# Start-up of the memory key/value projection: order of sums of squares, weight splits and PE waits

A Trainium2 kernel in raw Bass, reviewed for correctness before it was run.

## The reference

~~~python
import jax, jax.numpy as jnp
from jax import lax
import numpy as np
D_MODEL = 1024
BATCH = 1
SEQ = 256
DEPTH = 2
N_MIXERS = 2
MIX_WIDTH = D_MODEL
MEM_TOKENS = 256
MEM_HEADS = 4
MEM_WIDTH = MIX_WIDTH // 4
MEM_HEAD_DIM = MEM_WIDTH // MEM_HEADS
MAIN_WIDTH = MIX_WIDTH - MEM_WIDTH
ML_HEADS = 4
ML_HEAD_DIM = MAIN_WIDTH // ML_HEADS
ML_CHUNK = 64
CONV_WIDTH = 4
MLA_HEADS = 6
MLA_NOPE = 128
MLA_ROPE = 64
MLA_QK = MLA_NOPE + MLA_ROPE
MLA_V = MAIN_WIDTH // MLA_HEADS
Q_LORA = 384
KV_LORA = 128
ROPE_THETA = 10000.0
Q_BLOCK = 128
D_FF = 3584
N_EXPERTS = 8
TOP_K = 2
EPS = 1e-6
ML_IN = 4 * MAIN_WIDTH + 2 * ML_HEADS + MEM_WIDTH
MLA_IN = Q_LORA + KV_LORA + MLA_ROPE + MEM_WIDTH
kernel_name = "hybrid_mlstm_mla_memory_moe"
def split_cols(t, sizes):
    idx = np.cumsum(sizes)[:-1].tolist()
    return jnp.split(t, idx, axis=-1)
def rms_norm(x, g):
    xf = x.astype(jnp.float32)
    y = xf * lax.rsqrt(jnp.mean(xf * xf, axis=-1, keepdims=True) + EPS)
    return (y * g.astype(jnp.float32)).astype(x.dtype)
def swiglu(x, w_gate, w_up, w_down):
    return (jax.nn.silu(x @ w_gate) * (x @ w_up)) @ w_down
def causal_depthwise_conv(u, w):
    C = u.shape[-1]
    return lax.conv_general_dilated(
        u, w[:, None, :].astype(u.dtype), window_strides=(1,),
        padding=[(w.shape[0] - 1, 0)], dimension_numbers=('NWC', 'WIO', 'NWC'),
        feature_group_count=C)
def rope_tail(t, positions):
    half = MLA_ROPE // 2
    inv_freq = ROPE_THETA ** (-jnp.arange(half, dtype=jnp.float32) / half)
    ang = positions.astype(jnp.float32)[..., None] * inv_freq
    cos = jnp.cos(ang)[:, :, None, :]
    sin = jnp.sin(ang)[:, :, None, :]
    t_pass, t_rot = t[..., :-MLA_ROPE], t[..., -MLA_ROPE:]
    x1 = t_rot[..., :half].astype(jnp.float32)
    x2 = t_rot[..., half:].astype(jnp.float32)
    rot = jnp.concatenate([x1 * cos - x2 * sin, x2 * cos + x1 * sin], axis=-1).astype(t.dtype)
    return jnp.concatenate([t_pass, rot], axis=-1)
def memory_attention(mq, mem_k, mem_v, q_gain, k_gain):
    B, S, _ = mq.shape
    q = rms_norm(mq.reshape(B, S, MEM_HEADS, MEM_HEAD_DIM), q_gain)
    k = rms_norm(mem_k, k_gain)
    s = jnp.einsum('bshd,bmhd->bhsm', q, k).astype(jnp.float32) * MEM_HEAD_DIM ** -0.5
    p = jax.nn.softmax(s, axis=-1).astype(mem_v.dtype)
    return jnp.einsum('bhsm,bmhd->bshd', p, mem_v).reshape(B, S, MEM_WIDTH)
def mlstm_chunkwise(q, k, v, i_pre, log_f):
    B, S, H, Dh = q.shape
    L = ML_CHUNK
    NC = S // L
    f32 = jnp.float32
    def chunks(t):
        t = t.astype(f32).reshape((B, NC, L, H) + t.shape[3:])
        return jnp.moveaxis(t, (1, 3), (0, 2))
    xs = (chunks(q), chunks(k) * Dh ** -0.5, chunks(v), chunks(i_pre), chunks(log_f))
    causal = jnp.tril(jnp.ones((L, L), dtype=bool))
    def step(carry, inp):
        C, n, m = carry
        qc, kc, vc, ig, lf = inp
        b = jnp.cumsum(lf, axis=-1)
        log_d = jnp.where(causal, b[..., :, None] - b[..., None, :] + ig[..., None, :], -jnp.inf)
        inter = b + m[..., None]
        m_row = jnp.maximum(inter, jnp.max(log_d, axis=-1))
        d = jnp.exp(log_d - m_row[..., None])
        s_inter = jnp.exp(inter - m_row)
        qk = jnp.einsum('bhld,bhsd->bhls', qc, kc) * d
        num = jnp.einsum('bhls,bhsd->bhld', qk, vc) + s_inter[..., None] * jnp.einsum('bhvk,bhlk->bhlv', C, qc)
        den = jnp.sum(qk, axis=-1) + s_inter * jnp.einsum('bhk,bhlk->bhl', n, qc)
        h = num / jnp.maximum(jnp.abs(den), jnp.exp(-m_row))[..., None]
        b_last = b[..., -1]
        g = b_last[..., None] - b + ig
        m_new = jnp.maximum(b_last + m, jnp.max(g, axis=-1))
        w = jnp.exp(g - m_new[..., None])
        decay = jnp.exp(b_last + m - m_new)
        C_new = decay[..., None, None] * C + jnp.einsum('bhs,bhsv,bhsk->bhvk', w, vc, kc)
        n_new = decay[..., None] * n + jnp.einsum('bhs,bhsk->bhk', w, kc)
        return (C_new, n_new, m_new), h
    init = (jnp.zeros((B, H, Dh, Dh), f32), jnp.zeros((B, H, Dh), f32), jnp.zeros((B, H), f32))
    _, hs = lax.scan(step, init, xs)
    return jnp.moveaxis(hs, (0, 2), (1, 3)).reshape(B, S, H, Dh).astype(q.dtype)
def causal_block_attention(q, k, v):
    B, S, H, Dq = q.shape
    qh = q.transpose(0, 2, 1, 3)
    kh = k.transpose(0, 2, 1, 3)
    vh = v.transpose(0, 2, 1, 3)
    kpos = jnp.arange(S)
    scale = Dq ** -0.5
    def block(i):
        start = i * Q_BLOCK
        qb = lax.dynamic_slice_in_dim(qh, start, Q_BLOCK, axis=2)
        s = jnp.einsum('bhqd,bhkd->bhqk', qb, kh).astype(jnp.float32) * scale
        qpos = start + jnp.arange(Q_BLOCK)
        s = jnp.where(kpos[None, :] <= qpos[:, None], s, -jnp.inf)
        p = jax.nn.softmax(s, axis=-1).astype(vh.dtype)
        return jnp.einsum('bhqk,bhkd->bqhd', p, vh)
    out = lax.map(block, jnp.arange(S // Q_BLOCK))
    return jnp.moveaxis(out, 0, 1).reshape(B, S, H, v.shape[-1])
def mlstm_layer(xn, mem_k, mem_v, w_in, conv_w, b_i, b_f, h_norm, mq_norm, mk_norm, w_out):
    B, S, _ = xn.shape
    qk, v, o, ig, fg, mq = split_cols(xn @ w_in, [2 * MAIN_WIDTH, MAIN_WIDTH, MAIN_WIDTH, ML_HEADS, ML_HEADS, MEM_WIDTH])
    qk = jax.nn.silu(causal_depthwise_conv(qk, conv_w))
    q, k = jnp.split(qk, 2, axis=-1)
    heads = lambda t: t.reshape(B, S, ML_HEADS, ML_HEAD_DIM)
    i_pre = (ig + b_i).astype(jnp.float32)
    log_f = jax.nn.log_sigmoid((fg + b_f).astype(jnp.float32))
    h_tilde = mlstm_chunkwise(heads(q), heads(k), heads(v), i_pre, log_f)
    h = rms_norm(h_tilde, h_norm) * jax.nn.sigmoid(heads(o))
    y_mem = memory_attention(mq, mem_k, mem_v, mq_norm, mk_norm)
    return jnp.concatenate([h.reshape(B, S, MAIN_WIDTH), y_mem], axis=-1) @ w_out
def mla_layer(xn, positions, mem_k, mem_v, w_in, cq_norm, ckv_norm, w_uq, w_ukv, q_norm, k_norm, mq_norm, mk_norm, w_out):
    B, S, _ = xn.shape
    c_q, c_kv, k_r, mq = split_cols(xn @ w_in, [Q_LORA, KV_LORA, MLA_ROPE, MEM_WIDTH])
    q = (rms_norm(c_q, cq_norm) @ w_uq).reshape(B, S, MLA_HEADS, MLA_QK)
    kv = (rms_norm(c_kv, ckv_norm) @ w_ukv).reshape(B, S, MLA_HEADS, MLA_NOPE + MLA_V)
    k_nope, v = jnp.split(kv, [MLA_NOPE], axis=-1)
    k = jnp.concatenate([k_nope, jnp.broadcast_to(k_r[:, :, None, :], (B, S, MLA_HEADS, MLA_ROPE))], axis=-1)
    q = rope_tail(rms_norm(q, q_norm), positions)
    k = rope_tail(rms_norm(k, k_norm), positions)
    o = causal_block_attention(q, k, v)
    y_mem = memory_attention(mq, mem_k, mem_v, mq_norm, mk_norm)
    return jnp.concatenate([o.reshape(B, S, MAIN_WIDTH), y_mem], axis=-1) @ w_out
def moe_swiglu(xn, w_router, we_gate, we_up, we_down):
    logits = (xn @ w_router).astype(jnp.float32)
    top_v, top_i = lax.top_k(logits, TOP_K)
    top_w = jax.nn.softmax(top_v, axis=-1)
    gates = jnp.sum(jax.nn.one_hot(top_i, N_EXPERTS, dtype=jnp.float32) * top_w[..., None], axis=-2)
    y = jnp.zeros_like(xn)
    for e in range(N_EXPERTS):
        y = y + gates[..., e:e + 1].astype(xn.dtype) * swiglu(xn, we_gate[e], we_up[e], we_down[e])
    return y
def setup_inputs(seed: int = 0) -> dict:
    key = jax.random.key(seed)
    ks = iter(jax.random.split(key, 48))
    f32 = jnp.float32
    nrm = lambda shape, fan_in: jax.random.normal(next(ks), shape, f32) * fan_in ** -0.5
    gain = lambda n: 1.0 + 0.02 * jax.random.normal(next(ks), (n,), f32)
    x = jax.random.normal(next(ks), (BATCH, SEQ, D_MODEL), f32)
    mem = jax.random.normal(next(ks), (BATCH, MEM_TOKENS, D_MODEL), f32)
    offset = jax.random.randint(next(ks), (BATCH, 1), 0, 1024, dtype=jnp.int32)
    positions = offset + jnp.arange(SEQ, dtype=jnp.int32)[None, :]
    return {
        "x": x, "mem": mem, "positions": positions,
        "mem_norm": gain(D_MODEL), "w_mem_kv": nrm((D_MODEL, 2 * MEM_WIDTH), D_MODEL),
        "ln_mix0": gain(D_MODEL), "w_in0": nrm((D_MODEL, ML_IN), D_MODEL),
        "conv_w0": nrm((CONV_WIDTH, 2 * MAIN_WIDTH), CONV_WIDTH),
        "b_i0": 0.1 * jax.random.normal(next(ks), (ML_HEADS,), f32),
        "b_f0": 3.0 + 0.1 * jax.random.normal(next(ks), (ML_HEADS,), f32),
        "h_norm0": gain(ML_HEAD_DIM), "mq_norm0": gain(MEM_HEAD_DIM), "mk_norm0": gain(MEM_HEAD_DIM),
        "w_out0": nrm((MIX_WIDTH, D_MODEL), MIX_WIDTH),
        "ln_ffn0": gain(D_MODEL), "w_gate0": nrm((D_MODEL, D_FF), D_MODEL),
        "w_up0": nrm((D_MODEL, D_FF), D_MODEL), "w_down0": nrm((D_FF, D_MODEL), D_FF),
        "ln_mix1": gain(D_MODEL), "w_in1": nrm((D_MODEL, MLA_IN), D_MODEL),
        "cq_norm1": gain(Q_LORA), "ckv_norm1": gain(KV_LORA),
        "w_uq1": nrm((Q_LORA, MLA_HEADS * MLA_QK), Q_LORA),
        "w_ukv1": nrm((KV_LORA, MLA_HEADS * (MLA_NOPE + MLA_V)), KV_LORA),
        "q_norm1": gain(MLA_QK), "k_norm1": gain(MLA_QK),
        "mq_norm1": gain(MEM_HEAD_DIM), "mk_norm1": gain(MEM_HEAD_DIM),
        "w_out1": nrm((MIX_WIDTH, D_MODEL), MIX_WIDTH),
        "ln_ffn1": gain(D_MODEL), "w_router1": nrm((D_MODEL, N_EXPERTS), D_MODEL),
        "we_gate1": nrm((N_EXPERTS, D_MODEL, D_FF), D_MODEL),
        "we_up1": nrm((N_EXPERTS, D_MODEL, D_FF), D_MODEL),
        "we_down1": nrm((N_EXPERTS, D_FF, D_MODEL), D_FF),
    }
def reference(x, mem, positions, mem_norm, w_mem_kv,
              ln_mix0, w_in0, conv_w0, b_i0, b_f0, h_norm0, mq_norm0, mk_norm0, w_out0,
              ln_ffn0, w_gate0, w_up0, w_down0,
              ln_mix1, w_in1, cq_norm1, ckv_norm1, w_uq1, w_ukv1, q_norm1, k_norm1, mq_norm1, mk_norm1, w_out1,
              ln_ffn1, w_router1, we_gate1, we_up1, we_down1):
    B, M, _ = mem.shape
    mem_k, mem_v = jnp.split(rms_norm(mem, mem_norm) @ w_mem_kv, 2, axis=-1)
    mem_k = mem_k.reshape(B, M, MEM_HEADS, MEM_HEAD_DIM)
    mem_v = mem_v.reshape(B, M, MEM_HEADS, MEM_HEAD_DIM)
    h = x
    for layer in range(DEPTH):
        if layer % N_MIXERS == 0:
            h = h + mlstm_layer(rms_norm(h, ln_mix0), mem_k, mem_v, w_in0, conv_w0, b_i0, b_f0,
                                h_norm0, mq_norm0, mk_norm0, w_out0)
        else:
            h = h + mla_layer(rms_norm(h, ln_mix1), positions, mem_k, mem_v, w_in1, cq_norm1, ckv_norm1,
                              w_uq1, w_ukv1, q_norm1, k_norm1, mq_norm1, mk_norm1, w_out1)
        if layer % 2 == 0:
            h = h + swiglu(rms_norm(h, ln_ffn0), w_gate0, w_up0, w_down0)
        else:
            h = h + moe_swiglu(rms_norm(h, ln_ffn1), w_router1, we_gate1, we_up1, we_down1)
    return h
_drawn_inputs = setup_inputs
def setup_inputs(seed=0):
    import zlib
    import numpy as np
    out = dict(_drawn_inputs(seed))
    spreads = {}
    factors = {'mem_norm': 3.296,
     'b_i0': 64.0,
     'mq_norm0': 8.0,
     'mk_norm0': 4.388,
     'ln_mix1': 3.004,
     'cq_norm1': 4.691,
     'ckv_norm1': 3.122,
     'q_norm1': 2.763,
     'k_norm1': 4.873,
     'mq_norm1': 8.0,
     'mk_norm1': 8.0,
     'ln_ffn1': 4.959}
    for name, (base, spread) in spreads.items():
        noise = np.random.default_rng([zlib.crc32(name.encode()), seed]).standard_normal(out[name].shape)
        drawn = base * np.exp(spread * noise) if base else spread * noise
        out[name] = __import__('jax').numpy.asarray(drawn.astype(out[name].dtype))
    for name, factor in factors.items():
        out[name] = (out[name] * factor).astype(out[name].dtype)
    return out
~~~

## The kernel before

This version passed the check below.

Parts that the change does not touch are left out, as marked.

~~~python
from contextlib import ExitStack
import concourse.bass as bass
from concourse import mybir
F32 = mybir.dt.float32
F32R = mybir.dt.float32r
I32 = mybir.dt.int32
ALU = mybir.AluOpType
ACT = mybir.ActivationFunctionType
AX = mybir.AxisListType.X
P = 128
EPS = 1e-6
ROPE_THETA = 10000.0
NEG = -1e30
TWO_PI = (201 / 32, 2029 / 2**20, 3.0199159819e-07)
INV_2PI = 0.15915494309189535
HALF_PI = 1.5707963267948966
PI_BOUND = 3.1415925
MAGIC = 1.5 * 2**23
RSQRT_BITS = float(0x5F3759DF - 2**31)
ROOT_SCALE = (16.0 / 3.0) ** 2
RAW_SLOTS = 6
SPLIT_SLOTS = 6
CHUNK = 2048
PIECE = CHUNK // 2
# ... lines 25 to 32 left out
):
    _, S, D = x.shape
    TB = S // P
    KD = D // P
    MH = 4
    MEMW = w_mem_kv.shape[1] // 2
    MD = MEMW // MH
    MAIN = D - MEMW
    LH = b_i0.shape[0]
    LD = MAIN // LH
    QKB = 2 * MAIN // P
    QB = 384 // P
    TAPS = conv_w0.shape[0]
    NOPE = 128
    ROPE = MD
    HALF = ROPE // 2
    QKD = q_norm1.shape[0]
    AH = w_uq1.shape[1] // QKD
    VD = MAIN // AH
    QL = w_uq1.shape[0]
    NE = w_router1.shape[1]
    FF = w_gate0.shape[1]
    FC = 512
    NF = FF // FC
    FB = FC // P
    WIDE = (NF - 1) // 2
    WC = 2 * FC
    NU_MAX = 3
    UNITS = NE + NU_MAX
    HALF_SLOTS = P // 2
    RANK_OF_UNIT = (0, 1, 5, 2, 6, 3, 7, 4)
    NARROW_UNITS = (2, 4, 6)
    N_NARROW = len(NARROW_UNITS)
    assert (S, D, MD, LD, AH, QL) == (256, 1024, 64, 192, 6, 384) and FF % FC == 0 and NF % 2 == 1
    with ExitStack() as ctx:
        sem_of = {}
        def sem(name):
            if name not in sem_of:
                sem_of[name] = ctx.enter_context(nc.semaphore(name))
            return sem_of[name]
        def sb(name, shape, dt=F32, scope=ctx):
            return scope.enter_context(nc.sbuf_tensor(name, shape, dt))
        B = [ctx.enter_context(nc.psum_tensor(f"bank{i}", [P, 512], F32)) for i in range(8)]
# ... lines 76 to 108 left out
        G_QN, G_KN, G_MQ, G_MK = at, at + 1, (at + 2, at + 3), (at + 4, at + 5)
        G = {name: a for name, (a, _) in rows.items()}
# ... lines 111 to 182 left out
        x_rows = nc.dram_tensor("x_rows", [S + P, D], F32, kind="Internal").ap()
        h_rows = nc.dram_tensor("h_rows", [S + P, D], F32, kind="Internal").ap()
# ... lines 185 to 201 left out
        C_MEM = k_halves(w_mem_kv, 0, 2 * MEMW)[0]
        C_GM = k_halves(w_in0, 4 * MAIN, 2 * LH + MEMW)[0]
        C_QK = len(chunks)
        for t in range(8):
            k_halves(w_in0, t * 384, 384)
        C_V = C_QK + 8
# ... lines 208 to 210 left out
        C_FFN = len(chunks)
        FFN_CHUNKS = 6 * NF
# ... lines 213 to 217 left out
        C_UKV = C_IN1 + len(chunks)
        for t in range(3):
            add_chunk((2, 256), w_ukv1.rearrange("p (t a n) -> p t a n", t=3, a=2)[:, t])
        C_UQ = C_IN1 + len(chunks)
# ... lines 222 to 226 left out
        C_MOE = C_IN1 + len(chunks)
        sizes = {i: s for i, (s, _) in enumerate(first)} | {C_IN1 + i: s for i, (s, _) in enumerate(chunks)}
        straight = {i: v for i, (_, v) in enumerate(first)} | {C_IN1 + i: v for i, (_, v) in enumerate(chunks)}
        UP, DOWN = (KD // 2, FC), (2, D)
        WROW = (2, WC)
# ... lines 232 to 242 left out
        TERMS = ((0, 0), (0, 1), (1, 0))
        QUARTERS = ((0, 0), (0, 1), (1, 0), (1, 1))
# ... lines 245 to 251 left out
        GATE_BANKS, UP_BANKS = (0, 6), (1, 7)
        WIDE_STEP = 3 * WC // FC * 2
        SMALL = 8 + WIDE_STEP * (WIDE - 1)
        F = lambda ap: ap.bitcast(F32)
        raw_here = [sem(f"raw_here{i}") for i in range(RAW_SLOTS)]
        hi_ready, lo_ready, piece_used = sem("hi_ready"), sem("lo_ready"), sem("piece_used")
        EARLY = ("mem", "mix0")
        N_EARLY = 2 * KD
        N_ROW_DMAS = len(rows) - len(EARLY) + 2 + 4 + 1
        TILE_OUT0, TILE_IN1, TILE_OUT1 = 5, 7, 15
        TILE_UKV, TILE_UQ = TILE_IN1 + 2, TILE_IN1 + 5
        SCORE_BANK, PROB_BANK = (4, 5, 6, 7, 0, 6), (4, 5, 7, 4, 5, 4)
# ... lines 264 to 282 left out
        def _(sp):
            for t in range(TB):
                sp.dma_start(mem_rows[t], mem.rearrange("o (b p) d -> p (o b) d", p=P)[:, t, :]).then_inc(
                    sem(f"mem_here{t}"), 16)
            shape0, src0 = sizes[C_MEM], straight[C_MEM]
            for half, there in enumerate((sem("first_half_here"), raw_here[0])):
                k0, nk = pieces_of(shape0)[half]
                sp.dma_start(raw_piece(C_MEM, shape0, half), src0[:, k0:k0 + nk, :]).then_inc(there, 16)
            for t in range(TB):
                sp.dma_start(h[:, t, :], x.rearrange("o (b p) d -> p (o b) d", p=P)[:, t, :]).then_inc(
# ... lines 293 to 337 left out
            for c, src in straight.items():
                if c < C_FFN:
                    if c != C_MEM:
                        fetch(c, sizes[c], src)
                    if c == RAW_SLOTS - 1:
# ... lines 343 to 500 left out
        def _(pe):
            def mm(o, a, b, start, stop, **kw):
                return pe.matmul(o, a, b, start=start, stop=stop, skip_group_check=True, **kw)
            def transpose_rows(src, nk, bank0=0, normed=None, after=None):
                for t in range(TB):
# ... lines 506 to 509 left out
                    for k in range(0, nk, 2):
# ... lines 511 to 513 left out
                        if t == TB - 1:
                            last.then_inc(sem("xT_psum"), 1)
            def keep_busy(n, bank):
                for _ in range(n):
                    pe.transpose(B[bank][:, 0:P], ident[:, :], ident[:, :])
            tiles = [0]
            def columns(parts, n, bank, ready=None, between=None, rows_first=False, turn_order=(1, 2, 3, 4), inside=None,
# ... lines 521 to 527 left out
                for j, (c, shape, ks) in enumerate(parts):
# ... lines 529 to 532 left out
                        for tb in range(TB):
                            for half, (k0, nk) in enumerate(pieces_of(shape)):
                                w = [split_piece(x, c, shape, half) for x in wS]
                                for i, k in enumerate(ks[k0:k0 + nk]):
                                    last = product(w, i, k, tb, False, k == ks[-1])
                                if tb == TB - 1:
                                    last.then_inc(piece_used, 1)
                                    if inside and half == 0:
                                        inside()
                                elif half == 1:
                                    last.then_inc(sem("first_rows"), 1)
                        continue
                    for half, (k0, nk) in enumerate(pieces_of(shape)):
                        if ready is not None:
                            pe.wait_ge(sem("xT_ready"), ready + turn_order[ks[k0] // 2])
                        pe.wait_ge(lo_ready, 2 * c + half + 1)
                        w = [split_piece(x, c, shape, half) for x in wS]
                        for i, k in enumerate(ks[k0:k0 + nk]):
                            for tb in range(TB):
                                last = product(w, i, k, tb, seen == 0, seen == total - 1)
                            seen += 1
                        last.then_inc(piece_used, 1)
                        if behind_first and (j, half) == (0, 0):
                            behind_first()
                        if late and j == 1 and half == 0:
                            late()
            def proj(parts, n, ready=None, between=None, rows_first=False, turn_order=(1, 2, 3, 4), inside=None, late=None, behind_first=None):
                t = tiles[0]
                tiles[0] += 1
                if t >= 2:
                    pe.wait_ge(sem("tile_evacuated"), copied(t - 2))
                columns(parts, n, [tile_bank(t, tb) for tb in range(TB)], ready, between, rows_first, turn_order,
                        inside, late, behind_first=behind_first)
            def ukv(i):
                t, c = tiles[0], C_UKV + i
                tiles[0] += 1
                if i < 2:
                    pe.wait_ge(sem("tile_evacuated"), copied(t - 2))
                for half in range(2):
                    pe.wait_ge(lo_ready, 2 * c + half + 1)
                    w = [split_piece(x, c, (2, 256), half) for x in wS]
                    for tb in range(TB):
                        for a, b in TERMS:
                            last = mm(three_banks(t, tb)[:, half * 256:(half + 1) * 256],
                                      xT[a][:, 3, tb * P:(tb + 1) * P], w[b][:, 0, :], (a, b) == (0, 0), (a, b) == TERMS[-1])
                    last.then_inc(piece_used, 1)
            def uq(i):
                t = tiles[0]
                tiles[0] += 1
                pe.wait_ge(sem("tile_evacuated"), copied(t - (2 if i == 2 else 3)))
                columns([(C_UQ + i, (3, 384), range(3))], 384, [three_banks(t, tb) for tb in range(TB)])
            def full(c, n):
                return [(c, (KD // 2, n), range(0, 4)), (c + 1, (KD // 2, n), range(4, 8))]
            pe.wait_ge(sem("ident_ready"), 1)
            keep_busy(12, 6)
            for t in range(TB):
                pe.wait_ge(sem(f"mem_here{t}"), 16)
                for k in range(KD):
                    last = pe.transpose(B[k // 2][:, (k % 2) * S + t * P:(k % 2) * S + (t + 1) * P],
                                        mem_rows[t][:, k * P:(k + 1) * P], ident[:, :])
                    if t == TB - 1 and k % 2:
                        last.then_inc(sem("xT_psum"), 1)
                if t == 0:
                    pe.wait_ge(sem("early_rows_here"), 16 * len(EARLY))
                    pe.transpose(B[4][:, 0:N_EARLY], gain_rows[0:N_EARLY, :], ident[0:N_EARLY, 0:N_EARLY]).then_inc(
                        sem("gains_psum"), 1)
            keep_busy(28, 5)
            def x_turned():
                pe.wait_ge(sem("gains_ready"), 1)
                transpose_rows(lambda t, k: xr[:, t, k * P:(k + 1) * P], KD, bank0=4, normed=0)
            pe.wait_ge(sem("xT_ready"), 2)
            columns(full(C_MEM, 512), 512, B[0:2], ready=0, late=x_turned)
            pe.wait_ge(sem("xT_ready"), 6)
            proj(full(C_GM, 264), 264, ready=4)
            def rest_turned():
                pe.wait_ge(sem("rows_here"), 16 * N_ROW_DMAS)
                pe.transpose(B[2][:, 0:P], gain_rows[:, :], ident[:, :])
                pe.transpose(B[3][:, 0:TAPS * QKB], conv_rows[:, :], ident[0:TAPS * QKB, 0:TAPS * QKB]).then_inc(
                    sem("gains_psum"), 1)
            def gates_turned():
                pe.wait_ge(sem("tile_evacuated"), 1)
                for g in range(2):
                    for t in range(TB):
                        last = pe.transpose(B[6][0:LH, g * S + t * P:g * S + (t + 1) * P],
                                            gm[:, t, g * LH:(g + 1) * LH], ident[:, :])
                last.then_inc(sem("gates_psum"), 1)
                for pair in range(2):
                    for t in range(TB):
                        last = pe.transpose(B[7][:, pair * S + t * P:pair * S + (t + 1) * P],
                                            gm[:, t, 2 * LH + pair * P:2 * LH + (pair + 1) * P], ident[:, :])
                last.then_inc(sem("qmT_psum"), 1)
            def keys_turned():
                pe.wait_ge(sem("km_normed"), 1)
                for pair in range(2):
                    for t in range(TB):
                        last = pe.transpose(B[4][:, pair * S + t * P:pair * S + (t + 1) * P],
                                            km[:, t, pair * P:(pair + 1) * P], ident[:, :])
                last.then_inc(sem("kmT_psum"), 1)
            def peaks():
                pe.wait_ge(sem("gate_rows_ready"), 1)
                for g, row in enumerate((3, 5)):
                    for t in range(TB):
                        last = pe.transpose(B[5][:, (g * TB + t) * LH:(g * TB + t + 1) * LH],
                                            gr[:, row, t * P:(t + 1) * P], ident[0:LH, 0:LH])
                last.then_inc(sem("gate_cols_psum"), 1)
                for hd in range(LH):
                    last = mm(B[6 + hd // 2][:, (hd % 2) * S:(hd % 2 + 1) * S], headsel[:, hd, :], gr[:, 4, :], True, True)
                last.then_inc(sem("peak_psum"), 1)
            pe.wait_ge(sem("mem_copied"), 1)
            for t in range(4):
                if t >= 2:
                    pe.wait_ge(sem("qk_copied"), t - 1)
                if t == 1:
                    pe.wait_ge(sem("gains_ready"), 3)
                for j in range(2):
                    c = C_QK + 2 * t + j
                    for half in range(2):
                        pe.wait_ge(lo_ready, 2 * c + half + 1)
                        w = [split_piece(x, c, (4, 384), half) for x in wS]
                        for q in range(QB):
                            dst = B[2 * (t % 2) + q // 2][:, (q % 2) * S:(q % 2 + 1) * S]
                            for i in range(2):
                                k = 4 * j + 2 * half + i
                                for a, b in TERMS:
                                    last = mm(dst, w[a][:, i, q * P:(q + 1) * P], xT[b][:, k, :],
                                              start=(k == 0 and q % 2 == 0 and (a, b) == (0, 0)),
                                              stop=(k == KD - 1 and (a, b) == TERMS[-1]))
                        last.then_inc(piece_used, 1)
                        if (t, j, half) == (0, 0, 0):
                            gates_turned()
                    if (t, j) == (0, 0):
                        rest_turned()
                    if (t, j) == (1, 0):
                        keys_turned()
                    if (t, j) == (1, 1):
                        peaks()
            def mem_scores(layer, kmTs, heads=range(MH)):
# ... lines 670 to 797 left out
            for tb in range(TB):
                for j in range(4):
                    if (tb, j) == (0, 0):
                        pe.wait_ge(sem("xT_lo_pair"), 1)
                    elif j % 2 == 0 or (tb, j) == (0, 1):
                        pe.wait_ge(sem("xT_ready"), 12 + 2 * tb + j // 2 + 1)
                    last = ffn_piece(C_FFN, j, 0, tb)
                    if tb == TB - 1:
# ... lines 806 to 842 left out
            transpose_rows(lambda t, k: h[:, t, k * P:(k + 1) * P], KD, after=("rows_added", TB))
            keep_busy(10, 4)
            proj(full(C_IN1, 512), 512, ready=16)
            def c1_turned():
                pe.wait_ge(sem("tile_evacuated"), copied(TILE_IN1))
                transpose_rows(lambda t, k: c1[:, t, k * P:(k + 1) * P], 4)
            proj(full(C_IN1 + 2, 320), 320, between=c1_turned)
            pe.wait_ge(sem("xT_ready"), 22)
            ukv(0)
            ukv(1)
# ... lines 853 to 963 left out
            for t in range(TB):
# ... lines 965 to 968 left out
                last.then_inc(sem("logits_psum"), 1)
            keep_busy(8, 6)
            pe.wait_ge(sem("routed"), TB)
            mask = rt[:, 5]
# ... lines 973 to 1098 left out
            def unit(u, narrow=False, last=False):
# ... lines 1100 to 1132 left out
                pe.wait_ge(sem("y_scaled"), 2 * u + 2)
            keep_busy(6, 6)
            start_unit(0, first=True)
            for u in range(NE - 1):
# ... lines 1137 to 1141 left out
                with pe.If(n_over > j):
                    pe.wait_ge(sem("rows_kept"), TB)
                    pe.wait_ge(sem("h_added"), 4 * (j + 1))
                    start_unit(NE + j)
                    unit(NE + j, last=True)
                    if j + 1 < NU_MAX:
                        extra_unit(j + 1)
            extra_unit(0)
        @block.scalar
        def _(act):
            steps = [0]
            def step(ins):
                steps[0] += 1
                ins.then_inc(sem("act_step"), 1)
            def settle():
                act.wait_ge(sem("act_step"), steps[0])
            done = [0]
            def split_high(p, shape, more=0, lap=0):
                c, half = p // 2, p % 2
                if p == 2 * C_MEM:
                    act.wait_ge(sem("first_half_here"), 16)
                elif half == 0 or p == 2 * C_MEM + 1:
                    act.wait_ge(raw_here[c % RAW_SLOTS], 16 * (c // RAW_SLOTS + 1) + 16 * lap)
                if p >= SPLIT_SLOTS:
                    act.wait_ge(piece_used, p - SPLIT_SLOTS + 1 + 2 * more)
                act.activation(split_piece(w_hi, c, shape, half), raw_piece(c, shape, half), ACT.Copy).then_inc(hi_ready, 1)
            def splits_to(p):
                while done[0] <= p:
                    split_high(done[0], shape_of(done[0] // 2))
                    done[0] += 1
            def sumsq(rows_t, col, junk):
                return act.activation(junk, rows_t, ACT.Square, accum_out=stat[:, 0, col:col + 1])
            def norm_rows(halves_there):
                name, counts = halves_there
                for half in range(2):
                    for t in range(TB):
                        if half == 0:
                            act.wait_ge(sem(name), counts[t])
                        else:
                            rows_added[0] += 1
                            act.wait_ge(sem("rows_added"), rows_added[0])
                        r = slice(half * 512, (half + 1) * 512)
                        sumsq(h[:, t, r], 2 * t + half, xr[:, t, r]).then_inc(sem("sumsq_ready"), 1)
            rows_added = [0]
            def high_T(nk, base, gain, bank0=0, after=None, k0=0):
                for b in range(nk // 2):
                    act.wait_ge(sem("xT_psum"), base + b + 1)
                    if after is not None:
                        act.wait_ge(piece_used, after + b + 1)
                    for kk in range(2):
                        k = 2 * b + kk
                        ins = act.activation(xT_hi[:, k0 + k, :], B[bank0 + b][:, kk * S:(kk + 1) * S], ACT.Copy,
                                             scale=1.0 if gain is None else gains[:, gain + k:gain + k + 1])
                    ins.then_inc(sem("xT_hi_ready"), 1)
            def whole(c):
                act.wait_ge(piece_used, 2 * c)
            act.wait_ge(sem("pool_step"), 1)
            for name in EARLY:
                a, vec = rows[name]
                act.dma_start(gain_rows[a:a + KD, :], vec.rearrange("(k p) -> k p", p=P)).then_inc(
                    sem("early_rows_here"), 16)
            act.wait_ge(sem("ident_ready"), 1)
            act.activation(small[:, 63:64], iota[:, 0:1], ACT.Square)
            def mem_sumsq(t):
                act.wait_ge(sem(f"mem_here{t}"), 16)
                sumsq(mem_rows[t], t, flat3(qkT[:, :, :])[:, t * D:(t + 1) * D]).then_inc(sem("sumsq_ready"), 1)
            mem_sumsq(0)
            act.wait_ge(sem("gains_psum"), 1)
            act.activation(gains[:, 0:N_EARLY], B[4][:, 0:N_EARLY], ACT.Copy).then_inc(sem("gains_ready"), 1)
            act.wait_ge(sem("gains_ready"), 1)
            high_T(4, 0, G["mem"])
            splits_to(2 * C_MEM + 1)
            high_T(4, 2, G["mem"] + 4, bank0=2, k0=4)
            for t in range(TB):
                act.wait_ge(sem(f"x_here{t}"), 16)
                sumsq(h[:, t, :], TB + t, xr[:, t, :]).then_inc(sem("sumsq_ready"), 1)
            splits_to(2 * C_MEM + 2)
            mem_sumsq(1)
            splits_to(2 * C_GM + 1)
            high_T(KD, 4, G["mix0"], bank0=4, after=0)
            splits_to(2 * C_GM + 3)
            whole(C_MEM + 2)
            act.wait_ge(sem("rows_normed"), TB)
            for t in range(TB):
                act.activation(vm[:, t, :], B[t][:, MEMW:2 * MEMW], ACT.Copy, scale=stat[:, 4, t:t + 1]).then_inc(
                    sem("vm_copied"), 1)
            splits_to(2 * C_QK + 1)
            whole(C_GM + 2)
            for tb in range(TB):
                ins = act.activation(gm[:, tb, :], tile_bank(0, tb)[:, 0:264], ACT.Copy)
            ins.then_inc(sem("tile_evacuated"), 1)
            def qk_out(t):
                whole(C_QK + 2 * t + 2)
                if t >= 2:
                    act.wait_ge(sem("conv_done"), t - 1)
                for b in range(2):
                    n = min(2, QB - 2 * b)
                    act.activation(qk_in[:, t % 2, 2 * b:2 * b + n, TAPS - 1:],
                                   B[2 * (t % 2) + b][:, 0:n * S].rearrange("p (q s) -> p q s", q=n), ACT.Copy)
                for q in range(QB):
                    b = QB * t + q
                    w = (TAPS - 1) * QKB + b
                    ins = act.activation(qkT[:, b, :], B[2 * (t % 2) + q // 2][:, (q % 2) * S:(q % 2 + 1) * S], ACT.Copy,
                                         scale=convw[:, w:w + 1])
                ins.then_inc(sem("qk_copied"), 1)
            splits_to(2 * C_QK + 4)
            act.wait_ge(sem("gains_psum"), 2)
            act.activation(gains[:, N_EARLY:P], B[2][:, N_EARLY:P], ACT.Copy).then_inc(sem("gains_ready"), 1)
            act.activation(convw[:, :], B[3][:, 0:TAPS * QKB], ACT.Copy).then_inc(sem("gains_ready"), 1)
            act.wait_ge(sem("gains_ready"), 3)
            act.wait_ge(sem("gate_abs"), 1)
            step(act.activation(gr[:, 1, :], gr[:, 1, :], ACT.Exp, scale=-1.0))
            settle()
            act.activation(gr[:, 1, :], gr[:, 1, :], ACT.Ln, bias=1.0).then_inc(sem("gate_ln"), 1)
            splits_to(2 * C_QK + 6)
            qk_out(0)
            splits_to(2 * C_QK + 9)
            act.wait_ge(sem("gate_m"), 1)
            act.activation(gr[:, 5, :], gr[:, 5, :], ACT.Exp, scale=-1.0).then_inc(sem("gate_rows_ready"), 1)
            splits_to(2 * C_QK + 11)
            act.wait_ge(sem("kmT_psum"), 1)
            act.activation(kmT[:, :, :].rearrange("p a s -> p (a s)"), B[4][:, :], ACT.Copy).then_inc(sem("kmT_ready"), 1)
            qk_out(1)
            splits_to(2 * C_QK + 15)
            for hd in range(LH):
                act.wait_ge(sem("decay_exp"), hd + 1)
                act.activation(decay[:, hd, :], decay[:, hd, :], ACT.Exp, scale=-1.0).then_inc(sem("decay_ready"), 1)
            qk_out(2)
            splits_to(2 * C_V + 3)
            qk_out(3)
            splits_to(2 * C_V + 7)
            def mem_exps(layer):
                act.wait_ge(sem("mem_bias"), layer + 1)
                for hd in range(MH):
                    for t in range(TB):
                        c = t * MH + hd
                        ins = act.activation(pm(t, hd), B[hd][:, t * S:(t + 1) * S], ACT.Exp,
                                             bias=msmall[:, 1, c:c + 1], scale=msmall[:, 0, c:c + 1],
                                             accum_out=msmall[:, 2, c:c + 1])
                    ins.then_inc(sem("mem_probs"), 1)
            def mem_turned(layer, pmT):
                for hd in range(MH):
                    act.wait_ge(sem("mem_pT_psum"), MH * layer + hd + 1)
                    act.activation(pmT(hd), by_block(B[hd][:, :]), ACT.Copy).then_inc(sem("mem_pT"), 1)
# ... lines 1286 to 1602 left out
            act.wait_ge(sem("units_known"), 1)
            def extra_unit(j):
                n_over = act.value_load(unit_i[0:1, 3:4], min_val=0, max_val=NU_MAX)
                with act.If(n_over > j):
                    for i in range(4):
                        split_high(2 * C_MOE + i, UP, FFN_CHUNKS * (NE + j), NF * (NE + j))
                    gathered(NE + j)
                    act.wait_ge(sem("ys_hi"), 2 * j + 2)
                    unit(NE + j, last=True)
                    if j + 1 < NU_MAX:
                        extra_unit(j + 1)
            extra_unit(0)
        @block.vector
        def _(dve):
            steps = [0]
            def step(ins):
                steps[0] += 1
                ins.then_inc(sem("dve_step"), 1)
            def settle():
                dve.wait_ge(sem("dve_step"), steps[0])
            def chain(ins):
                step(ins)
                settle()
            done = [0]
            def split_low(p, shape, more=0):
                c, half = p // 2, p % 2
                dve.wait_ge(hi_ready, p + 1 + 2 * more)
                dve.tensor_tensor(split_piece(w_lo, c, shape, half), raw_piece(c, shape, half),
                                  F(split_piece(w_hi, c, shape, half)), ALU.subtract).then_inc(lo_ready, 1)
            def splits_to(p):
                while done[0] <= p:
                    split_low(done[0], shape_of(done[0] // 2))
                    done[0] += 1
            def variance(n, width, c0=0):
                chain(dve.tensor_scalar(stat[:, 1, c0:c0 + n], stat[:, 0, c0:c0 + n], ROOT_SCALE / width, ROOT_SCALE * EPS,
                                        ALU.mult, ALU.add))
            def rsqrt(n, c0=0):
                v, t, r = stat[:, 1, c0:c0 + n], stat[:, 2, c0:c0 + n], stat[:, 4, c0:c0 + n]
                chain(dve.tensor_scalar(r.bitcast(I32), v.bitcast(I32), -0.5, RSQRT_BITS, ALU.mult, ALU.add))
                chain(dve.tensor_tensor(t, r, r, ALU.mult))
                chain(dve.tensor_tensor(t, t, v, ALU.mult))
                chain(dve.scalar_tensor_tensor(out=t, in0=t, scalar=-10.0 / 3.0, in1=t, op0=ALU.add, op1=ALU.mult))
                chain(dve.scalar_tensor_tensor(out=r, in0=t, scalar=5.0, in1=r, op0=ALU.add, op1=ALU.mult))
                chain(dve.tensor_tensor(t, r, r, ALU.mult))
                chain(dve.scalar_tensor_tensor(out=t, in0=t, scalar=9.0 / 64.0, in1=v, op0=ALU.mult, op1=ALU.mult))
                chain(dve.scalar_tensor_tensor(out=r, in0=t, scalar=-3.0, in1=r, op0=ALU.add, op1=ALU.mult))
            sums = [2 * TB]
            def norm_rows():
                sums[0] += 2 * TB
                dve.wait_ge(sem("sumsq_ready"), sums[0])
                chain(dve.tensor_reduce(stat[:, 3, 0:TB], stat[:, 0, 0:2 * TB].rearrange("p (t a) -> p t a", t=TB), AX, ALU.add))
                chain(dve.tensor_scalar(stat[:, 1, 0:TB], stat[:, 3, 0:TB], ROOT_SCALE / D, ROOT_SCALE * EPS, ALU.mult, ALU.add))
                rsqrt(TB)
                for t in range(TB):
                    dve.tensor_scalar(xr[:, t, :], h[:, t, :], stat[:, 4, t:t + 1], None, ALU.mult).then_inc(
                        sem("rows_normed"), 1)
            def low_T(nk, base, gain, bank0=0, k0=0):
                for b in range(nk // 2):
                    dve.wait_ge(sem("xT_hi_ready"), base + b + 1)
                    for kk in range(2):
                        k = 2 * b + kk
                        ins = dve.scalar_tensor_tensor(
                            out=xT_lo[:, k0 + k, :], in0=B[bank0 + b][:, kk * S:(kk + 1) * S],
                            scalar=1.0 if gain is None else gains[:, gain + k:gain + k + 1],
                            in1=F(xT_hi[:, k0 + k, :]), op0=ALU.mult, op1=ALU.subtract)
                    ins.then_inc(sem("xT_ready"), 1)
            dve.wait_ge(sem("gains_ready"), 1)
            low_T(4, 0, G["mem"])
            splits_to(2 * C_MEM + 1)
            low_T(4, 2, G["mem"] + 4, bank0=2, k0=4)
            splits_to(2 * C_MEM + 2)
            dve.wait_ge(sem("sumsq_ready"), 2 * TB)
            variance(2 * TB, D)
            rsqrt(2 * TB)
            for t in range(TB):
                dve.tensor_scalar(xr[:, t, :], h[:, t, :], stat[:, 4, TB + t:TB + t + 1], None, ALU.mult).then_inc(
                    sem("rows_normed"), 1)
            splits_to(2 * C_GM + 1)
            low_T(KD, 4, G["mix0"], bank0=4)
            splits_to(2 * C_GM + 3)
            for t in range(TB):
                dve.wait_ge(sem("vm_copied"), t + 1)
                ins = dve.tensor_scalar(km[:, t, :], B[t][:, 0:MEMW], stat[:, 4, t:t + 1], None, ALU.mult)
            ins.then_inc(sem("mem_copied"), 1)
            splits_to(2 * C_QK + 1)
            dve.wait_ge(sem("mem_copied"), 1)
            def head_sums(src, dst, scratch):
                chain(dve.tensor_tensor(scratch, src, src, ALU.mult))
                chain(dve.tensor_reduce(dst, scratch, AX, ALU.add))
            kmv = km[:, :, :].rearrange("p t (h d) -> p (t h) d", h=MH)
            head_sums(kmv, stat[:, 0, 0:TB * MH], og[:, 0, 0:TB * MEMW].rearrange("p (n d) -> p n d", n=TB * MH))
            splits_to(2 * C_QK + 3)
            dve.wait_ge(sem("bias_here"), 16 * 3)
            dve.wait_ge(sem("gates_psum"), 1)
            step(dve.tensor_scalar(gr[:, 0, :], B[6][0:LH, 0:S], gate_bias[:, 0:1], None, ALU.add))
            chain(dve.tensor_scalar(gr[:, 2, :], B[6][0:LH, S:2 * S], gate_bias[:, 1:2], None, ALU.add))
            dve.scalar_tensor_tensor(out=gr[:, 1, :], in0=gr[:, 2, :], scalar=-1.0, in1=gr[:, 2, :], op0=ALU.mult,
                                     op1=ALU.max).then_inc(sem("gate_abs"), 1)
            step(dve.tensor_scalar(gr[:, 2, :], gr[:, 2, :], 0.0, None, ALU.min))
            dve.wait_ge(sem("qmT_psum"), 1)
            step(dve.tensor_copy(qmT[:, :, :].rearrange("p a s -> p (a s)"), B[7][:, :]))
            dve.wait_ge(sem("tile_evacuated"), 1)
            head_sums(gm[:, :, 2 * LH:].rearrange("p t (h d) -> p t h d", h=MH),
                      stat[:, 0, 8:16].rearrange("p (t h) -> p t h", t=TB),
                      og[:, 1, 0:TB * MEMW].rearrange("p (t h d) -> p t h d", t=TB, h=MH))
            splits_to(2 * C_QK + 5)
            variance(16, MD)
            rsqrt(16)
            step(dve.tensor_copy(msmall[:, 0, :], stat[:, 4, 8:16]))
            dve.tensor_tensor(kmv, kmv, stat[:, 4, 0:TB * MH].unsqueeze(2).to_broadcast([P, TB * MH, MD]),
                              ALU.mult).then_inc(sem("km_normed"), 1)
            splits_to(2 * C_QK + 7)
            dve.wait_ge(sem("gate_ln"), 1)
            settle()
            chain(dve.tensor_tensor(gr[:, 2, :], gr[:, 2, :], gr[:, 1, :], ALU.subtract))
            dve.wait_ge(sem("consts_ready"), 1)
            chain(dve.memset(gr[:, 7, :], 1.0))
            chain(dve.tensor_tensor_scan(gr[:, 6, :], gr[:, 7, :], gr[:, 2, :], 0.0, ALU.mult, ALU.add))
            chain(dve.tensor_tensor(gr[:, 3, :], gr[:, 0, :], gr[:, 6, :], ALU.subtract))
            chain(dve.tensor_tensor_scan(gr[:, 4, :], gr[:, 7, :], gr[:, 3, :], 0.0, ALU.mult, ALU.max))
            dve.tensor_tensor(gr[:, 5, :], gr[:, 6, :], gr[:, 4, :], ALU.add).then_inc(sem("gate_m"), 1)
            def conv(t, behind_tap=()):
                dve.wait_ge(sem("qk_copied"), t + 1)
                for tap in range(TAPS - 2, -1, -1):
                    if tap < TAPS - 2:
                        settle()
                    for q in range(QB):
                        b = QB * t + q
                        ins = dve.scalar_tensor_tensor(
                            out=qkT[:, b, :], in0=qk_in[:, t % 2, q, tap:tap + S],
                            scalar=convw[:, tap * QKB + b:tap * QKB + b + 1], in1=qkT[:, b, :],
                            op0=ALU.mult, op1=ALU.add)
                        if tap == 0 and q == QB - 1:
# ... lines 1736 to 1887 left out
            def low_block(t, b):
                if (t, b) != (0, 0):
                    dve.wait_ge(sem("xT_hi_ready"), 12 + 2 * t + b + 1)
                for kk in range(4):
# ... lines 1892 to 1900 left out
                    if (t, k) == (0, 1):
                        ins.then_inc(sem("xT_lo_pair"), 1)
                ins.then_inc(sem("xT_ready"), 1)
            second_half_added(0)
            low_block(0, 0)
# ... lines 1906 to 2342 left out
_INS = [
# ... lines 2344 to 2349 left out
def kernel(**inputs):
# ... lines 2351 to 2356 left out
    for name in _INS:
        a = _np.ascontiguousarray(inputs[name])
        arrays[f"in_{name}_dram"] = a
        args.append(nc.dram_tensor(f"in_{name}_dram", a.shape, _mybir.dt.from_np(a.dtype), kind="ExternalInput").ap())
    shape = tuple(inputs["x"].shape)
    args.append(nc.dram_tensor("out_0_dram", shape, _mybir.dt.float32, kind="ExternalOutput").ap())
# ... lines 2363 to 2366 left out
~~~

## The change

The change shortens the kernel's opening. ScalarE takes both memory-row sums of squares while it waits for data, and ScalarE and VectorE split the first half-chunk of `w_mem_kv` before the gains arrive. The projection of the memory tokens can then begin as soon as the first pair of transposed blocks is ready, relying on the per-piece waits inside `columns`. The PE filler is halved because less waiting remains to be covered.

~~~diff
--- before.py
+++ after.py
@@ -595,13 +595,12 @@
                 if t == 0:
                     pe.wait_ge(sem("early_rows_here"), 16 * len(EARLY))
                     pe.transpose(B[4][:, 0:N_EARLY], gain_rows[0:N_EARLY, :], ident[0:N_EARLY, 0:N_EARLY]).then_inc(
                         sem("gains_psum"), 1)
-            keep_busy(28, 5)
+            keep_busy(14, 5)
             def x_turned():
                 pe.wait_ge(sem("gains_ready"), 1)
                 transpose_rows(lambda t, k: xr[:, t, k * P:(k + 1) * P], KD, bank0=4, normed=0)
-            pe.wait_ge(sem("xT_ready"), 2)
             columns(full(C_MEM, 512), 512, B[0:2], ready=0, late=x_turned)
             pe.wait_ge(sem("xT_ready"), 6)
             proj(full(C_GM, 264), 264, ready=4)
             def rest_turned():
@@ -1204,9 +1203,11 @@
             act.activation(small[:, 63:64], iota[:, 0:1], ACT.Square)
             def mem_sumsq(t):
                 act.wait_ge(sem(f"mem_here{t}"), 16)
                 sumsq(mem_rows[t], t, flat3(qkT[:, :, :])[:, t * D:(t + 1) * D]).then_inc(sem("sumsq_ready"), 1)
-            mem_sumsq(0)
+            for t in range(TB):
+                mem_sumsq(t)
+            splits_to(2 * C_MEM)
             act.wait_ge(sem("gains_psum"), 1)
             act.activation(gains[:, 0:N_EARLY], B[4][:, 0:N_EARLY], ACT.Copy).then_inc(sem("gains_ready"), 1)
             act.wait_ge(sem("gains_ready"), 1)
             high_T(4, 0, G["mem"])
@@ -1214,10 +1215,8 @@
             high_T(4, 2, G["mem"] + 4, bank0=2, k0=4)
             for t in range(TB):
                 act.wait_ge(sem(f"x_here{t}"), 16)
                 sumsq(h[:, t, :], TB + t, xr[:, t, :]).then_inc(sem("sumsq_ready"), 1)
-            splits_to(2 * C_MEM + 2)
-            mem_sumsq(1)
             splits_to(2 * C_GM + 1)
             high_T(KD, 4, G["mix0"], bank0=4, after=0)
             splits_to(2 * C_GM + 3)
             whole(C_MEM + 2)
@@ -1665,8 +1664,9 @@
                             out=xT_lo[:, k0 + k, :], in0=B[bank0 + b][:, kk * S:(kk + 1) * S],
                             scalar=1.0 if gain is None else gains[:, gain + k:gain + k + 1],
                             in1=F(xT_hi[:, k0 + k, :]), op0=ALU.mult, op1=ALU.subtract)
                     ins.then_inc(sem("xT_ready"), 1)
+            splits_to(2 * C_MEM)
             dve.wait_ge(sem("gains_ready"), 1)
             low_T(4, 0, G["mem"])
             splits_to(2 * C_MEM + 1)
             low_T(4, 2, G["mem"] + 4, bank0=2, k0=4)
~~~

## The check

The check is the build for the chip, then a run in the instruction-level simulator with its race detector on. The run must end, and the outputs must be finite and agree with the reference within bounds. The ways it can end:

A. it passes
B. a data race: two accesses to the same memory (SBUF, PSUM or DRAM) that nothing orders, a PSUM bank conflict among them
C. a semaphore race: a wait that different increments can meet, or an increment or clear that is not ordered with a wait and can change what the wait sees
D. deadlock or hang: instructions wait on each other for ever, whether the build finds the cycle, the simulator stops, or the run times out
E. NaN or inf turns up in an output or on the way
F. wrong values: finite, but they differ from the reference by more than the check allows
G. a read of memory that was never written or still holds another tile's data, or an access out of bounds
H. the build refuses the kernel: no space, an operand or instruction that the hardware rules do not allow, or a check of the builder such as low-precision accumulation
I. the chip stops the program with an error

## The review, before the run

**PSUM banks 0 and 1 (highest risk).** The memory transposes write `B[k // 2]`, so bank 0 holds k=0,1, bank 1 holds k=2,3, bank 2 holds k=4,5 and bank 3 holds k=6,7. Each k fills 256 columns, so each bank is full.

ScalarE's `high_T(4, 0, G["mem"])` reads banks 0 and 1 and raises `xT_hi_ready` once per bank. VectorE's `low_T(4, 0, G["mem"])` reads the same banks again and raises `xT_ready` to 1 after bank 0 and to 2 after bank 1.

The projection `columns(full(C_MEM, 512), 512, B[0:2], ready=0, late=x_turned)` puts its results into those same two banks. Row block 0 goes to `B[0]` and row block 1 to `B[1]`, 512 columns each. The later reads `B[t][:, MEMW:2 * MEMW]` and `B[t][:, 0:MEMW]` confirm this layout.

For j=0, half=0 the PE now waits for two things:
- `xT_ready` ≥ 0 + `turn_order[0]` = 1.
- `lo_ready` ≥ 2·0+0+1 = 1.

Then `for tb in range(TB)` runs under k=0, so its second turn writes `B[1]` with only `xT_ready` ≥ 1 behind it. `xT_ready` = 1 says bank 0 has been read. Bank 1 may still be under VectorE's two `scalar_tensor_tensor` reads (b=1), and ScalarE's bank 1 reads are not ordered against the PE either. The wait for 2 comes only at half=1, after bank 1 has been overwritten for k=0 and k=1.

Before the change, two things closed this. One was the explicit `pe.wait_ge(sem("xT_ready"), 2)`. The other was that VectorE's first `lo_ready` came from `splits_to(2 * C_MEM + 1)`, behind the whole of `low_T(4, 0, ...)`. The change removes the first and moves the new `splits_to(2 * C_MEM)` ahead of `low_T`, so `lo_ready` = 1 no longer implies anything about bank 1. No other shown wait gives the order.

The overlap is plausible in time. By the Trainium skill's VectorE page, a 256-element PSUM read costs about (120+256)/0.96 ≈ 390 ns, so the two take about 780 ns. The PE reaches `B[1]` after three 512-column products, about 640 ns if warm at one column per cycle. A detector that works from ordering needs no overlap. If the write wins, `xT_lo` for k=2,3 is also wrong. The Trainium skill's PSUM page calls a same-bank, same-quadrant access by two engines a collision.

**Bank 0.** `xT_ready` = 1 follows VectorE's reads of bank 0, which follow ScalarE's via `xT_hi_ready`. Safe.

**Operands of the first products.** `xT_hi` and `xT_lo` for k=0,1 are complete at `xT_ready` = 1. `w_lo` piece 0 is complete at `lo_ready` = 1, after `hi_ready` = 1. Safe.

**Banks 2 and 3.** `columns` does not write them. `x_turned` uses banks 4 and up. Safe.

**Early gains in bank 4.** `x_turned` waits for `gains_ready` before it overwrites them. Safe.

**`sumsq_ready`.** Two memory sums and two x sums still make 4, matching VectorE's `2 * TB`. The junk areas in `qkT` are disjoint per t. Safe.

**Split counts.** With C_MEM=0 and C_GM=2, `splits_to(2 * C_GM + 1)` covers pieces up to 5, so dropping `splits_to(2 * C_MEM + 2)` on ScalarE loses nothing. Pieces 0 to 5 fit the 6 slots without a `piece_used` wait.

**Deadlock.** ScalarE's early `split_high(0)` waits only for `first_half_here`, a DMA. The PE transposes that give `gains_psum` and `xT_psum` wait on DMAs and `ident_ready`. VectorE's early split waits on ScalarE alone. No cycle.

**`keep_busy(14, 5)`.** It writes bank 5 as filler, as before. Only the length changed, and no shown wait counts those transposes.

**Shapes, dtypes, numerics.** Unchanged.

The least trusted place is the first `tb` = 1 product of the memory projection into `B[1]`.

A 4%, B 90%, C 1%, D 1%, E 1%, F 2%, G 1%, H 0%, I 0%.

Forecast: B.

## The result

The version failed with a data race.

~~~text
PsumBankConflict: PSUM bank conflict (core 0): PE WRITE(bank1) and the earlier Activation READ(bank1) both use PSUM bank 1, partitions 0-31, and nothing orders them: the earlier instruction is Activation instruction #11 and engine PE is only synchronized with Activation instructions through #9. Two engines may not access one 2048-byte PSUM bank within the same 32-partition quadrant at the same time, reads included and whether or not their bytes overlap (here partitions 0-127 on Activation and 0-127 on PE): the bank is one single-ported RAM per partition and the hardware does not arbitrate. On trn2 the NEFF runs to completion and NRT reports TRAINIUM_NC_ERROR_TYPE_PSUM_COLLISION (NRT_EXEC_COMPLETED_WITH_ERR, code 1004), a colliding read can return corrupted data and a colliding Activation or DVE write is mostly dropped; measured for every pairing of a PE write, an Activation read or write and a DVE read or write in one block, clean across quadrants and across banks. Order the two with a semaphore wait, or put them on different banks. (neuron-cc's scheduler fences such pairs, in a pass concourse does not run; Tile serializes the accesses to each PSUM bank.)
Prior Instruction I-12257 : ACT Activation out=[dt.float32r@xT_hi_set+768:[[2048, 128], [1, 256]]] in=[dt.float32@bank1_set+256:[[512, 128], [1, 256]], 0, dt.float32@gains_set+3:[[128, 128], [1, 1]], 0] func=ActivationFunctionType.Copy  update:S[xT_hi_ready]++1
Current Instruction I-2866 :  PE Matmult out=[dt.float32@bank1_set:[[512, 128], [1, 512]]] in=[dt.float32r@w_hi_set:[[6144, 128], [1, 512]], dt.float32r@xT_hi_set+128:[[2048, 128], [1, 128]]] start_tensor_calc=True stop_tensor_calc=False tile_size=(128, 128) tile_position=(0, 0) 
~~~

## The repair

A later version passed the same check. Against the failing version:

~~~diff
--- before.py
+++ after.py
@@ -578,33 +578,34 @@
                     last.then_inc(piece_used, 1)
             def uq(i):
                 t = tiles[0]
                 tiles[0] += 1
                 pe.wait_ge(sem("tile_evacuated"), copied(t - (2 if i == 2 else 3)))
                 columns([(C_UQ + i, (3, 384), range(3))], 384, [three_banks(t, tb) for tb in range(TB)])
             def full(c, n):
                 return [(c, (KD // 2, n), range(0, 4)), (c + 1, (KD // 2, n), range(4, 8))]
             pe.wait_ge(sem("ident_ready"), 1)
-            keep_busy(12, 6)
+            keep_busy(12, 7)
             for t in range(TB):
                 pe.wait_ge(sem(f"mem_here{t}"), 16)
                 for k in range(KD):
-                    last = pe.transpose(B[k // 2][:, (k % 2) * S + t * P:(k % 2) * S + (t + 1) * P],
+                    last = pe.transpose(B[(2, 3, 5, 6)[k // 2]][:, (k % 2) * S + t * P:(k % 2) * S + (t + 1) * P],
                                         mem_rows[t][:, k * P:(k + 1) * P], ident[:, :])
                     if t == TB - 1 and k % 2:
                         last.then_inc(sem("xT_psum"), 1)
                 if t == 0:
                     pe.wait_ge(sem("early_rows_here"), 16 * len(EARLY))
                     pe.transpose(B[4][:, 0:N_EARLY], gain_rows[0:N_EARLY, :], ident[0:N_EARLY, 0:N_EARLY]).then_inc(
                         sem("gains_psum"), 1)
-            keep_busy(14, 5)
+            keep_busy(14, 7)
             def x_turned():
                 pe.wait_ge(sem("gains_ready"), 1)
+                pe.wait_ge(sem("xT_ready"), 4)
                 transpose_rows(lambda t, k: xr[:, t, k * P:(k + 1) * P], KD, bank0=4, normed=0)
             columns(full(C_MEM, 512), 512, B[0:2], ready=0, late=x_turned)
             pe.wait_ge(sem("xT_ready"), 6)
             proj(full(C_GM, 264), 264, ready=4)
             def rest_turned():
                 pe.wait_ge(sem("rows_here"), 16 * N_ROW_DMAS)
                 pe.transpose(B[2][:, 0:P], gain_rows[:, :], ident[:, :])
                 pe.transpose(B[3][:, 0:TAPS * QKB], conv_rows[:, :], ident[0:TAPS * QKB, 0:TAPS * QKB]).then_inc(
                     sem("gains_psum"), 1)
@@ -1204,21 +1205,21 @@
             def mem_sumsq(t):
                 act.wait_ge(sem(f"mem_here{t}"), 16)
                 sumsq(mem_rows[t], t, flat3(qkT[:, :, :])[:, t * D:(t + 1) * D]).then_inc(sem("sumsq_ready"), 1)
             for t in range(TB):
                 mem_sumsq(t)
             splits_to(2 * C_MEM)
             act.wait_ge(sem("gains_psum"), 1)
             act.activation(gains[:, 0:N_EARLY], B[4][:, 0:N_EARLY], ACT.Copy).then_inc(sem("gains_ready"), 1)
             act.wait_ge(sem("gains_ready"), 1)
-            high_T(4, 0, G["mem"])
+            high_T(4, 0, G["mem"], bank0=2)
             splits_to(2 * C_MEM + 1)
-            high_T(4, 2, G["mem"] + 4, bank0=2, k0=4)
+            high_T(4, 2, G["mem"] + 4, bank0=5, k0=4)
             for t in range(TB):
                 act.wait_ge(sem(f"x_here{t}"), 16)
                 sumsq(h[:, t, :], TB + t, xr[:, t, :]).then_inc(sem("sumsq_ready"), 1)
             splits_to(2 * C_GM + 1)
             high_T(KD, 4, G["mix0"], bank0=4, after=0)
             splits_to(2 * C_GM + 3)
             whole(C_MEM + 2)
             act.wait_ge(sem("rows_normed"), TB)
             for t in range(TB):
@@ -1661,21 +1662,21 @@
                     for kk in range(2):
                         k = 2 * b + kk
                         ins = dve.scalar_tensor_tensor(
                             out=xT_lo[:, k0 + k, :], in0=B[bank0 + b][:, kk * S:(kk + 1) * S],
                             scalar=1.0 if gain is None else gains[:, gain + k:gain + k + 1],
                             in1=F(xT_hi[:, k0 + k, :]), op0=ALU.mult, op1=ALU.subtract)
                     ins.then_inc(sem("xT_ready"), 1)
             splits_to(2 * C_MEM)
             dve.wait_ge(sem("gains_ready"), 1)
-            low_T(4, 0, G["mem"])
+            low_T(4, 0, G["mem"], bank0=2)
             splits_to(2 * C_MEM + 1)
-            low_T(4, 2, G["mem"] + 4, bank0=2, k0=4)
+            low_T(4, 2, G["mem"] + 4, bank0=5, k0=4)
             splits_to(2 * C_MEM + 2)
             dve.wait_ge(sem("sumsq_ready"), 2 * TB)
             variance(2 * TB, D)
             rsqrt(2 * TB)
             for t in range(TB):
                 dve.tensor_scalar(xr[:, t, :], h[:, t, :], stat[:, 4, TB + t:TB + t + 1], None, ALU.mult).then_inc(
                     sem("rows_normed"), 1)
             splits_to(2 * C_GM + 1)
             low_T(KD, 4, G["mix0"], bank0=4)
~~~

## Which parts matter

Each of these was run through the same check:

- the repair without its part at lines 587 to 587 (from `keep_busy(12, 6)`) of the failing version: passed the check
- only the part of the repair at lines 591 to 591 (from `last = pe.transpose(B[k // 2][:, (k % 2) * S + t * P:(k % 2) * S + (t `) of the failing version: read memory that it had not written, or went out of bounds ("RuntimeError: Attempt to read data for psum tensor bank0 (id: 1) accessed memory that's uninitialized")
- only the part of the repair at lines 1213 to 1215 (from `high_T(4, 0, G["mem"])`) of the failing version: failed with a data race ("PsumBankConflict: PSUM bank conflict (core 0): Activation READ(bank2) and the earlier PE WRITE(bank2) both use PSUM bank 2, partitions 0-31, and nothing orders them: the earlier instruction is PE instruction #27 and engine Activation is only synchronized with PE instructions through #23. Two engines may not access one 2048-byte PSUM bank within the same 32-partition quadrant at the same time, reads included and whether or not their bytes overlap (here partitions 0-127 on PE and 0-127 on Activation): the bank is one single-ported RAM per partition and the")
- only the part of the repair at lines 1670 to 1672 (from `low_T(4, 0, G["mem"])`) of the failing version: failed with a data race ("PsumBankConflict: PSUM bank conflict (core 0): DVE READ(bank2) and the earlier PE WRITE(bank2) both use PSUM bank 2, partitions 0-31, and nothing orders them: the earlier instruction is PE instruction #27 and engine DVE is only synchronized with PE instructions through #23. Two engines may not access one 2048-byte PSUM bank within the same 32-partition quadrant at the same time, reads included and whether or not their bytes overlap (here partitions 0-127 on PE and 0-127 on DVE): the bank is one single-ported RAM per partition and the hardware does not ar")
- the repair without its part at lines 591 to 591 (from `last = pe.transpose(B[k // 2][:, (k % 2) * S + t * P:(k % 2) * S + (t `) of the failing version: failed with a data race ("PsumBankConflict: PSUM bank conflict (core 0): Activation READ(bank2) and the earlier PE WRITE(bank2) both use PSUM bank 2, partitions 0-31, and nothing orders them: the earlier instruction is PE instruction #27 and engine Activation is only synchronized with PE instructions through #23. Two engines may not access one 2048-byte PSUM bank within the same 32-partition quadrant at the same time, reads included and whether or not their bytes overlap (here partitions 0-127 on PE and 0-127 on Activation): the bank is one single-ported RAM per partition and the")
- the repair without its part at lines 599 to 602 (from `keep_busy(14, 5)`) of the failing version: failed with a data race ("PsumBankConflict: PSUM bank conflict (core 0): Activation READ(bank5) and the earlier PE WRITE(bank5) both use PSUM bank 5, partitions 0-31, and nothing orders them: the earlier instruction is PE instruction #43 and engine Activation is only synchronized with PE instructions through #27. Two engines may not access one 2048-byte PSUM bank within the same 32-partition quadrant at the same time, reads included and whether or not their bytes overlap (here partitions 0-127 on PE and 0-127 on Activation): the bank is one single-ported RAM per partition and the")

## Why

**The banks.** In the failing version the memory-row transposes write `B[k // 2]`, so the turned columns for k=2 and k=3 sit in bank 1. ScalarE's `high_T(4, 0, G["mem"])` and VectorE's `low_T(4, 0, G["mem"])` read them there. The projection `columns(full(C_MEM, 512), 512, B[0:2], ready=0, late=x_turned)` writes its two row blocks to banks 0 and 1.

**The lost order.** The removed line `pe.wait_ge(sem("xT_ready"), 2)` held every product until banks 0 and 1 had both been read. The remaining wait for the first half-chunk is `ready + turn_order[ks[k0] // 2]` = 0 + 1. `xT_ready` = 1 covers bank 0 only.

`lo_ready` ≥ 1 does not help either. VectorE's new `splits_to(2 * C_MEM)` stands ahead of `low_T`. With k=0, `for tb in range(TB)` then reaches tb=1 and writes bank 1.

**The message.** The PE operand `xT_hi_set+128` with output `bank1_set` is k=0, tb=1. The ScalarE output `xT_hi_set+768` is 3·256, so k=3, read from `bank1_set+256`.

The ScalarE code counts out to match: two DMA starts, the small `Square`, two `mem_sumsq`, one split and the gains copy make seven. The bank 0 copies are then #8 and #9, and the bank 1 copies #10 and #11. The PE is "only synchronized with Activation instructions through #9", which is what `xT_ready` = 1 gives. VectorE's bank 1 reads are equally unordered by the code; the tool named the ScalarE read.

**The repair.** The turned rows move to banks `(2, 3, 5, 6)`, and `high_T` and `low_T` follow with `bank0=2` and `bank0=5`. Banks 0 and 1 then hold nothing unread when the projection starts, so the wait of 1 is enough. This removes the conflict itself while keeping the early start.

The three moves belong together:
- With only the transposes moved, ScalarE still looks in bank 0, and the run reports uninitialised memory there.
- With only ScalarE's reads moved, or with everything but the transposes, ScalarE reads bank 2 after PE #23 (t=1, k=1) with nothing ordering it after the write of PE #27 (t=1, k=5).
- With only VectorE's reads moved, VectorE has the same conflict.

**The filler.** Bank 5 now holds k=4 and k=5, so `keep_busy(14, 5)` had to leave it. Without the part at lines 599 to 602, PE #43 conflicts with ScalarE's bank 5 read. Counting 12 fillers, 8 transposes, 1 gains transpose and 8 transposes gives 29, so #43 is the last of the 14 fillers.

**Other parts.** The change of `keep_busy(12, 6)` to bank 7 is not needed, since the repair passes without it. The reordered sums of squares and the early splits remain in the passing version. The early VectorE split does bear on the fault: it stops `lo_ready` from giving, by queue position, the order that the removed wait gave.

**Not settled.** The added `pe.wait_ge(sem("xT_ready"), 4)` in `x_turned` was only removed together with the filler's move. The products before `x_turned` wait for `xT_ready` ≥ 3, which does not cover bank 6. They also wait for `lo_ready` ≥ 3, which VectorE raises behind its bank 6 reads in queue order. The body of `transpose_rows` is partly left out, and a wait on `rows_normed` there might cover those reads too. No run shows whether the added wait is needed.

A smaller repair is to restore `pe.wait_ge(sem("xT_ready"), 2)` before `columns`, giving up part of the early start (not run).

## On a chip

Yes, it can do harm when the two accesses overlap: the Trainium skill's PSUM page says two engines on one bank and quadrant raise `PSUM_COLLISION`, with status 1004 and mostly wrong data for the colliding read. By the code, a PE write ahead of VectorE's reads would also spoil `xT_lo` for k=2 and k=3, and one ahead of ScalarE's copies would spoil `xT_hi` as well. No run shown measures whether the accesses overlap on a chip.

## The review in hindsight

The review forecast B and named the place that failed: the first tb=1 product into `B[1]` at k=0. The deciding step set `turn_order[0]` = 1 against the two banks that `columns` writes at once. It then checked that the moved `splits_to(2 * C_MEM)` had also taken away the order that `lo_ready` used to carry.

Two small points remain. It named the bank 1 reads of both VectorE and ScalarE, and both are unordered; the tool reported ScalarE's copy into `xT_hi`. Of the damage it named only `xT_lo`, while a PE write ahead of ScalarE's copy would spoil `xT_hi` as well. Its timing estimate also took three matmuls per `product` as given, though that body is not printed; the forecast did not depend on it.

## What to carry to other kernels

When a wait that looks redundant is removed, list every bank the following loop writes before its next wait, not only the operands it reads. A wait that covers the operands may say nothing about earlier readers of the output banks. When work is moved ahead of a queue's other instructions, check which orderings its semaphore used to carry by position alone. If buffers are moved to cure this, move the writer and all readers together, and check every other write to the new banks, fillers and later stages included.
